# A change to a kernel

A Trainium2 kernel in raw Bass. Each change is traced through the code before it is run; then its result is given, and at the end why.

## The inputs

From the reference program:

~~~python
D_MODEL = 1024
BATCH = 1
SEQ = 512
DEPTH = 1
DEC_BATCH = 8
DEC_SEQ = 1
PAST_LEN = 2048
PAGE_SIZE = 128
MLA_HEADS = 16
Q_LORA = 384
KV_LORA = 256
NOPE_DIM = 64
ROPE_DIM = 32
V_DIM = 64
ROPE_THETA = 10000.0
Q_BLOCK = 128
SM_SCALE = 1.0 / math.sqrt(NOPE_DIM + ROPE_DIM)
SSM_EXPAND = 2
D_INNER = SSM_EXPAND * D_MODEL
SSM_HEAD_DIM = 64
SSM_HEADS = D_INNER // SSM_HEAD_DIM
SSM_GROUPS = 8
HEADS_PER_GROUP = SSM_HEADS // SSM_GROUPS
D_STATE = 128
CONV_W = 4
CONV_DIM = D_INNER + 2 * SSM_GROUPS * D_STATE
SSD_CHUNK = 128
D_FF = 4 * D_MODEL
EPS = 1e-6
IN_SPLITS = (Q_LORA, KV_LORA, ROPE_DIM, D_INNER, CONV_DIM, SSM_HEADS, D_MODEL, D_MODEL)
D_IN_PROJ = sum(IN_SPLITS)
kernel_name = "hybrid_mla_ssd_gated_decode_step"
~~~

The reference program's inputs, by name, type and shape:

~~~text
x_prompt: float32 [1, 512, 1024]
x_sample: float32 [8, 1, 1024]
cache_kv_latent: float32 [1, 160, 128, 256]
cache_k_rope: float32 [1, 160, 128, 32]
state_ssm: float32 [1, 8, 32, 64, 128]
state_conv: float32 [1, 8, 3, 4096]
page_table: int32 [8, 16]
w_in: float32 [1, 1024, 8896]
g_pre_mix: float32 [1, 1024]
g_q: float32 [1, 384]
w_uq: float32 [1, 384, 16, 96]
g_kv: float32 [1, 256]
w_uk: float32 [1, 256, 16, 64]
w_uv: float32 [1, 256, 16, 64]
w_conv: float32 [1, 4, 4096]
b_conv: float32 [1, 4096]
dt_bias: float32 [1, 32]
a_log: float32 [1, 32]
d_skip: float32 [1, 32]
g_ssm: float32 [1, 2048]
w_br_attn: float32 [1, 1024, 1024]
w_br_ssm: float32 [1, 2048, 1024]
w_out: float32 [1, 1024, 1024]
g_post_mix: float32 [1, 1024]
g_pre_mlp: float32 [1, 1024]
w_up: float32 [1, 1024, 4096]
w_down: float32 [1, 4096, 1024]
g_post_mlp: float32 [1, 1024]
~~~

## The kernel

This version passes the check below. Parts that the changes do not touch are left out, as marked.

~~~python
import numpy as np
import concourse.bass as bass
from concourse import mybir
from contextlib import ExitStack
F32 = mybir.dt.float32
F32R = mybir.dt.float32r
I32 = mybir.dt.int32
ALU = mybir.AluOpType
ACT = mybir.ActivationFunctionType
AX = mybir.AxisListType
P = 128
D_MODEL, SEQ, NB = 1024, 512, 8
T = SEQ + NB
# ... lines 14 to 23 left out
CHUNK = 128
NCH = SEQ // CHUNK
KT = D_MODEL // P
TOKT = 65
# ... lines 28 to 49 left out
LIN_N = LIN_F + KT
LIN_G = LIN_N + 2
LIN_H = LIN_G + 8 * 12
CH_C = len(PRE_CH)
CH_D = CH_C + len(FIRST_CH) + 7 * len(STEADY_CH) + len(LAST_CH)
CH_OV = CH_D + 2 * NB
CH_E = CH_OV + 2
CH_F = CH_E + KT
CH_G = CH_F + KT
N_CHUNKS = CH_G + 8 * 8
# ... lines 60 to 63 left out
        self.index, self.slot, self.turn = index, slot, turn
    def next(self):
        return Place(self.index + 1, 1 - self.slot, self.turn + self.slot)
def fixed(n):
    return Place(n, n % 2, n // 2)
def looped(base, per, i, k):
    return Place(i * per + (base + k), (base + k) % 2, i * (per // 2) + (base + k) // 2)
def c_place(base, first, steady, last, i, name):
    if isinstance(i, int) and i == 0:
        return fixed(base + first.index(name))
    start = base + len(first)
    if isinstance(i, int) and i == GROUPS:
        return fixed(start + 7 * len(steady) + last.index(name))
# ... lines 77 to 84 left out
    def link(self, ins):
        self.local += 1
        ins.then_inc(self.sem, 1)
        self.eng.wait_ge(self.sem, self.i * self.per + (self.base + self.local))
# ... lines 89 to 97 left out
SEMAPHORES = """w_loaded0 w_loaded1 w_split w_used w_hi_done dve_chain act_chain lin_done lin_free
    x_in consts_in ones_set pe_gate sp_gate act_gate exp_alog sq_x stat_done rstd_diag norm_val norm_hi act_ready
    dt_raw kpe_ready lat_sq sp_ln cs_ready rows_tr rows_ready kv_val kv_out kpe_out arena_free
    hist_in conv_out raw_act conv_acc conv_tanh xc_ready qbd_hi_s q_ready k_act v_act
    sdm_ready sdec_mm st_in0 st_in1 st_new st_out0 st_out1 scores max_bias exp_done prob_ready
    pt_done pt_ready pv_done o_ready csm_ready a_row a_seg a_exp b_ready y_done state_ready state_out
# ... lines 104 to 110 stand in the diff
                    ("gpostmlp", 8), ("dskip", 16), ("dtbias", 1), ("alog", 1), ("conv", 8 * 4 * 5)):
        SMALL[name] = (at, n)
        at += n
    return at
N_SMALL = _lay_small()
def build_layer(nc, d, o):
    ctx = ExitStack()
    with ctx:
# ... lines 119 to 122 left out
        w_stage = sb("w_stage", [P, 2, 1024])
        w_hi = sb("w_hi", [P, 2, 1024], F32R)
        w_lo = sb("w_lo", [P, 2, 1024], F32R)
# ... lines 126 to 167 left out
        def part(n, pat=None, **kw):
            v = arena[:, at[0]:at[0] + n]
            at[0] += n
            assert at[0] <= ARENA, at[0]
            return v.rearrange(pat, **kw) if pat else v
        x_sb = part(KT * T, "p (k t) -> p k t", k=KT)
        sq = part(KT * T, "p (k t) -> p k t", k=KT)
        lat = part(5 * T, "p (k t) -> p k t", k=5)
        dtw = part(5 * T, "p (k t) -> p k t", k=5)
        at[0] = 0
        raw = part(4 * RAWW, "p (k t) -> p k t", k=4)
        Kt = part(2 * T, "p (h t) -> p h t", h=2)
        xc = part(4 * CONVW, "p (k t) -> p k t", k=4)
        cacc_flat = part(2 * CONVW)
        cacc = cacc_flat.rearrange("p (k t) -> p k t", k=2)
        sC = cacc_flat[:, 0:NB * STATE].rearrange("p (b n) -> p b n", b=NB)
        sz = part(2 * T, "p (k t) -> p k t", k=2)
        yT = part(2 * T, "p (k t) -> p k t", k=2)
        state = part(256)
        sT = arena[:, at[0]:at[0] + 1024].rearrange("p (b n) -> p b n", b=NB)
        sqg = arena[:, at[0]:at[0] + 2 * T].rearrange("p (k t) -> p k t", k=2)
        seg = part(512, "p (h l) -> p h l", h=HPG)
        ecs = part(512, "p (h l) -> p h l", h=HPG)
        rtmp = arena[:, at[0]:at[0] + T]
        Mt = part(512, "p (h l) -> p h l", h=HPG)
        Cx = part(512, "p (h l) -> p h l", h=HPG)
        xdt = part(256)
        xdte = part(256)
        Brow = part(128)
        V = part(512, "p (c v) -> p c v", c=NCH)
        Pq = part(1024, "p (u s) -> p u s", u=2)
        PT = part(512)
        sS = part(2048, "p (t b n) -> p t b n", t=2, b=NB)
        Qt = part(2 * T, "p (h t) -> p h t", h=2)
        at[0] = 0
        kT0 = part(PAGES * 256, "p (j c) -> p j c", j=PAGES)
        kT1 = o_attn[:, :, :].rearrange("p k t -> p (k t)").rearrange("p (j c) -> p j c", j=PAGES)
        kr = part(PAGES * 256, "p (j c) -> p j c", j=PAGES)
        ropek = part(PAGES * PAGE, "p (j t) -> p j t", j=PAGES)
        Pexp = part(PAST + 4)
        PTs = part(256, "p (j h) -> p j h", j=PAGES)
        sga = part(KT * T, "p (k t) -> p k t", k=KT)
        tg = diag_flat
        ol_sb = diag_flat[0:16, 0:256]
        at[0] = 0
        x2 = part(KT * T, "p (k t) -> p k t", k=KT)
        etmp = arena[:, at[0]:at[0] + 2 * T].rearrange("p (k t) -> p k t", k=2)
# ... lines 215 to 220 stand in the diff
            a, _ = SMALL[name]
            return small[:, bass.ds(k + a, 1)] if not isinstance(k, int) else small[:, a + k:a + k + 1]
        def lin_cols(pl, lo=0, hi=P):
# ... lines 224 to 226 left out
        def at_g(ap3, g):
            if isinstance(g, int):
                return ap3[:, g, :]
            return ap3[:, bass.ds(g, 1), :].rearrange("p a b -> p (a b)")
# ... lines 231 to 236 left out
        S = {n: sem(n) for n in SEMAPHORES}
        block = ctx.enter_context(nc.Block())
        @block.sync
        def _(sp):
            def load_chunk(n, slot):
                sp.dma_start(w_stage[:, slot, :],
                             d["wall"][bass.ds(n, 1), :, :].rearrange("a p c -> p (a c)") if not isinstance(n, int)
                             else d["wall"][n, :, :]).then_inc(S[f"w_loaded{slot}"], 16)
            def next_chunk(n, slot):
                sp.wait_ge(S["w_split"], n - 1)
                load_chunk(n, slot)
            def stream(first, last):
                pairs = (last - first) // 2
                with sp.Fori(0, pairs) as i:
                    for j in range(2):
                        next_chunk(i * 2 + (first + j), (first + j) % 2)
                if (last - first) % 2:
                    next_chunk(last - 1, (last - 1) % 2)
            for k in range(4):
                sp.dma_start(x_sb[:, 2 * k:2 * k + 2, :], d["xT"][:, 2 * k:2 * k + 2, :]).then_inc(S["x_in"], 16)
# ... lines 257 to 281 left out
            with sp.Fori(1, NB // 2) as i:
# ... lines 283 to 289 left out
            sp.wait_ge(S["lin_free"], LIN_OV)
            for k in range(4):
                sp.dma_start(x2[:, 2 * k:2 * k + 2, :], d["xT"][:, 2 * k:2 * k + 2, :]).then_inc(S["x_again"], 16)
            stream(CH_F, N_CHUNKS)
            for k in range(KT):
                sp.wait_ge(S["y_val"], k + 1)
                sp.dma_start(o["yT"][:, k, :], mix[:, k, :]).then_inc(S["y_out"], 16)
# ... lines 297 to 307 stand in the diff
                if not isinstance(pl.index, int) or pl.index >= 2:
                    pe.wait_ge(S["lin_free"], pl.index - 1)
# ... lines 310 to 316 stand in the diff
                n = len(offs)
                first = True
# ... lines 319 to 324 stand in the diff
                                           r[:, hf * HALF:(hf + 1) * HALF],
                                           start=(k == 0 and p == 0), stop=(k == n - 1 and p == 2))
                            if first and opens:
                                open_chunk(ch, mm)
                            first = False
                mm.then_inc(S["lin_done"], 1)
            def act_rhs(n=KT):
                return [(act_hi[:, k, :], act_lo[:, k, :]) for k in range(n)]
            def mid_rhs(a, n):
                return [(mid_hi[:, k, :], mid_lo[:, k, :]) for k in range(a, a + n)]
            def statistics(out, src, n):
                for c in range(8):
                    for k in range(n):
                        mm = pe.matmul(out[:, c:c + 1], src[:, k, TOKT * c:TOKT * (c + 1)], ones[:, 0:1],
                                       start=(k == 0), stop=(k == n - 1))
                return mm
            def broadcast_stat(pl):
                free_slot(pl)
                for hf in range(2):
                    mm = pe.matmul(lin[:, pl.slot, hf, 0:HALF], ones[0:TOKT, :], diag[0:TOKT, 4 * hf:4 * hf + 4, :],
                                   start=True, stop=True)
                mm.then_inc(S["lin_done"], 1)
# ... lines 347 to 359 stand in the diff
            statistics(Pb[0:TOKT, 0, 0:8], sq[:, 3:5, :], 2).then_inc(S["stat_done"], 1)
            pe.wait_ge(S["rstd_diag"], 2)
            broadcast_stat(fixed(7))
# ... lines 363 to 365 left out
            for c in range(NCH):
                pe.transpose(Pb[:, 3, 32 * c:32 * c + 32], cs3[:, CHUNK * c:CHUNK * (c + 1)], ident[0:32, 0:32])
            for c in range(NCH):
                tr = pe.transpose(Pb[:, 3, 128 + 32 * c:160 + 32 * c], dtw[0:32, 0, CHUNK * c:CHUNK * (c + 1)],
                                  ident[0:32, 0:32])
            tr.then_inc(S["rows_tr"], 1)
            def group(i):
# ... lines 373 to 375 left out
                def project(name, between=None):
                    if has_in:
                        linear(c_lin(i, name), c_chunk(i, name), K8, act_rhs(), between=between)
# ... lines 379 to 382 left out
                def scores(u):
# ... lines 384 to 386 left out
                    pe.matmul(Pb[:, pb, 0:(q + 1) * P], Qt[0:96, h, q * P:(q + 1) * P], Kt[0:96, h, 0:(q + 1) * P],
                              start=True, stop=False)
                    pe.matmul(Pb[:, pb, q * P:(q + 1) * P], ident[:, :], amask[:, :],
                              start=False, stop=True).then_inc(S["scores"], 1)
                def transposes(u):
                    q, pb = u % 4, u % 2
                    pe.wait_ge(S["prob_ready"], g * 8 + (u + 1))
                    for j in range(q + 1):
                        tr = pe.transpose(Pb[:, 2, j * P:(j + 1) * P], Pq[:, pb, j * P:(j + 1) * P], ident[:, :])
                    tr.then_inc(S["pt_done"], 1)
                def values(u):
                    h, q, pb = u // 4, u % 4, u % 2
                    pe.wait_ge(S["pt_ready"], g * 8 + (u + 1))
                    for j in range(q + 1):
                        mm = pe.matmul(Pb[64 * h:64 * h + 64, pb, 0:P], V[:, j, 64 * h:64 * h + 64],
# ... lines 402 to 413 left out
                def scan_back(c):
# ... lines 415 to 417 left out
                    for h in range(HPG):
                        out = Pb[64 * (h % 2):64 * (h % 2) + 64, 3, P * (h // 2):P * (h // 2) + P]
# ... lines 420 to 422 left out
                    pe.matmul(Pb[:, 3, 256:512], Brow[:, :], xdte[:, :], start=True, stop=True
                              ).then_inc(S["y_done"], 1)
                pe.wait_ge(S["act_ready"], KT + 5)
                for h in range(2):
                    linear(c_lin(i, f"uq{h}"), c_chunk(i, "UQ"), [k * 256 + h * P for k in range(3)], mid_rhs(0, 3),
                           opens=(h == 0))
                ch = c_chunk(i, "UKV")
# ... lines 430 to 444 left out
                pe.wait_ge(S["lin_free"], c_lin(i, "uq1").index + 1)
# ... lines 446 to 465 left out
                pe.wait_ge(S["lin_free"], c_lin(i, "uv").index + 1)
# ... lines 467 to 489 left out
                statistics(Pb[0:TOKT, 2, 0:8], sqg, 2).then_inc(S["g_stat"], 1)
# ... lines 491 to 502 left out
            def row(i, odd):
# ... lines 504 to 515 left out
                for n in range(4):
                    for k in range(2):
                        pe.matmul(Pb[0:16, n, :], qlb[:, k, :], (kT0, kT1)[odd][:, 4 * n:4 * n + 4, k * P:(k + 1) * P],
                                  start=(k == 0), stop=False)
                    mm = pe.matmul(Pb[0:16, n, :], qpb[lo:lo + 32, :], ropek[lo:lo + 32, 4 * n:4 * n + 4, :],
                                   start=False, stop=True)
                mm.then_inc(S["sc_done"], 1)
                for j, name in enumerate(("ga", "gb")):
                    linear(pl_of(name), looped(CH_D, 4, i, 2 * odd + j), K8, act_rhs())
# ... lines 525 to 534 left out
                pe.wait_ge(S["lin_free"], pl_of("PT").index + 1)
# ... lines 536 to 544 left out
                pe.wait_ge(S["lin_free"], pl_of("OL").index + 1)
# ... lines 546 to 550 left out
            with pe.Fori(0, NB // 2) as i:
# ... lines 552 to 556 left out
            for pr in range(8):
                ch = fixed(CH_OV + pr // 4)
                if pr % 4 == 0:
                    pe.wait_ge(S["w_split"], ch.index + 1)
                for k in range(2):
# ... lines 562 to 564 left out
                    for n, (w, r) in enumerate(((w_hi, view[0]), (w_hi, view[1]), (w_lo, view[0]))):
                        mm = pe.matmul(lin[:, pl.slot, 0, 16 * pr:16 * pr + 16], w[:, ch.slot, off:off + P], r,
                                       start=(k == 0 and n == 0), stop=(k == 1 and n == 2))
                        if pr % 4 == 0 and k == 0 and n == 0:
                            open_chunk(ch, mm)
# ... lines 570 to 572 left out
            with pe.Fori(0, KT // 2) as i:
                for j in range(2):
                    linear(looped(LIN_E, 2, i, j), looped(CH_E, 2, i, j), K8, mid_rhs(0, KT))
            pe.wait_ge(S["mg_ready"], KT)
# ... lines 577 to 600 stand in the diff
                    up(lambda k: looped(la, 24, i, k), lambda k: looped(ca, 16, i, k))
                    down(lambda k: looped(la + 4, 24, i, k), lambda k: looped(ca + 4, 16, i, k), j, i * 2 + j)
            la, ca = LIN_G + 4 + 72, CH_G + 4 + 48
# ... lines 604 to 611 stand in the diff
        def _(act):
            chain = Chain(act, S["act_chain"])
            def done(pl):
                act.wait_ge(S["lin_done"], pl.index + 1)
            def round_chunk(ch):
                act.wait_ge(S[f"w_loaded{ch.slot}"], ch.turn * 16 + 16)
# ... lines 618 to 626 stand in the diff
            round_chunk(fixed(0))
            for k in range(KT):
                act.wait_ge(S["norm_val"], k + 1)
                act.activation(act_hi[:, k, :], sq[:, k, :], ACT.Copy).then_inc(S["norm_hi"], 1)
            round_chunk(fixed(1))
# ... lines 632 to 634 left out
            for k in range(5):
                round_chunk(fixed(2 + k))
                done(fixed(2 + k))
                act.activation(cols(sq[:, k, :]), lin_cols(fixed(2 + k)), ACT.Square).then_inc(S["lat_sq"], 1)
# ... lines 639 to 641 left out
            for k in range(5):
                act.wait_ge(S["norm_val"], KT + k + 1)
                act.activation(mid_hi[:, k, :], sq[:, k, :], ACT.Copy).then_inc(S["norm_hi"], 1)
            act.dma_start(o["kvT"], sq[:, 3:5, :]).then_inc(S["kv_out"], 16)
# ... lines 646 to 651 left out
            def group(i):
# ... lines 653 to 664 left out
                def raw_evac(k, between=None):
                    if has_in:
                        round_chunk(c_chunk(i, IN_LIN[k]).next())
                    if between:
                        between()
# ... lines 670 to 675 left out
                def z_evac():
                    for k in range(2):
                        pl = c_lin(i, f"z{k}")
                        if not has_rest:
                            round_chunk(c_chunk(i, f"z{k}").next())
# ... lines 681 to 683 left out
                def conv_tanh(k):
                    act.wait_ge(S["conv_acc"], i * 4 + (k + 1))
                    act.activation(xc[:, k, :], cacc[:, k % 2, :], ACT.Tanh).then_inc(S["conv_tanh"], 1)
                def finish_inputs():
                    if has_rest:
# ... lines 689 to 697 stand in the diff
                    for t in range(2):
                        if has_rest:
                            act.wait_ge(S[f"st_out{t}"], i * 16)
                        src = d["state"][:, bass.ds(i * 4 + 2 * t, 2), :, :] if has_rest \
                            else d["state"][:, 2 * t:2 * t + 2, :, :]
                        act.dma_start(sS[:, t], src.rearrange("b h p n -> (h p) b n")).then_inc(S[f"st_in{t}"], 16)
                if not has_rest:
# ... lines 705 to 711 stand in the diff
                    q, pb = u % 4, u % 2
                    act.wait_ge(S["max_bias"], g * 8 + (u + 1))
                    act.activation(Pq[:, pb, 0:(q + 1) * P], Pb[:, pb, 0:(q + 1) * P], ACT.Exp,
                                   bias=sm[:, 2 + pb:3 + pb], scale=SM_SCALE, accum_out=sm[:, 4 + pb:5 + pb]
                                   ).then_inc(S["exp_done"], 1)
                round_chunk(c_chunk(i, "UKV"))
# ... lines 718 to 724 left out
                round_chunk(c_chunk(i, "UKV").next())
# ... lines 726 to 735 left out
                def weights_out(u):
                    q = u % 4
                    act.wait_ge(S["pt_done"], g * 8 + (u + 1))
                    act.activation(PT[:, 0:(q + 1) * P], Pb[:, 2, 0:(q + 1) * P], ACT.Copy).then_inc(S["pt_ready"], 1)
                def output_out(u):
                    h, q, pb = u // 4, u % 4, u % 2
                    act.wait_ge(S["pv_done"], g * 8 + (u + 1))
                    act.activation(at_g(o_attn[64 * h:64 * h + 64], g)[:, q * P:(q + 1) * P],
                                   Pb[64 * h:64 * h + 64, pb, 0:P], ACT.Copy).then_inc(S["o_ready"], 1)
                for c in range(NCH):
# ... lines 746 to 756 left out
                    if c < NCH - 1:
                        raw_evac(c + 1, between=lambda: weights_out(u))
                    else:
                        if has_in:
                            round_chunk(c_chunk(i, "z1"))
                        weights_out(u)
                    output_out(u)
                    if has_in and c == NCH - 1:
                        round_chunk(c_chunk(i, "z1").next())
# ... lines 766 to 778 left out
                act.activation(sqg[:, :, :], yT[:, :, :], ACT.Square).then_inc(S["sqg_ready"], 1)
# ... lines 780 to 809 left out
            round_chunk(fixed(CH_D + 1))
            per = len(ROW_LIN)
            def row(b, last):
# ... lines 813 to 815 left out
                act.activation(Pexp[0:16, 0:PAST], Pb[0:16, :, :].rearrange("p a b -> p (a b)"), ACT.Exp,
# ... lines 817 to 821 left out
                act.activation(cols(at_g(sga, b)), lin_cols(pl_of("ga")), ACT.Tanh, scale=0.5
# ... lines 823 to 825 left out
                round_chunk(looped(CH_D, 2, b, 2))
                if not last:
# ... lines 828 to 830 left out
                    round_chunk(looped(CH_D, 2, b, 3))
            with act.Fori(0, NB - 1) as b:
                row(b, False)
            row(NB - 1, True)
            act.wait_ge(S["lin_free"], LIN_OV)
            act.activation(olat_hi[:, :], olat[:, :, :, :].rearrange("p k b h -> p (k b h)"), ACT.Copy
                           ).then_inc(S["olat_hi_s"], 1)
            round_chunk(fixed(CH_OV + 1))
            round_chunk(fixed(CH_E))
# ... lines 840 to 843 left out
            with act.Fori(0, KT // 2) as i:
                for j in range(2):
                    round_chunk(looped(CH_E, 2, i, j + 1))
                    act.wait_ge(S["mg_val"], i * 2 + (j + 1))
                    act.activation(at_g(act_hi, i * 2 + j), etmp[:, j, :], ACT.Copy).then_inc(S["mg_hi"], 1)
            with act.Fori(0, KT // 2) as i:
                for j in range(2):
                    pl = looped(LIN_F, 2, i, j)
                    round_chunk(looped(CH_F, 2, i, j + 1))
                    done(pl)
                    act.activation(cols(at_g(sq2, i * 2 + j)), lin_cols(pl), ACT.Square).then_inc(S["mix_sq"], 1)
            for k in range(KT):
                act.wait_ge(S["x2_val"], k + 1)
                act.activation(sq2[:, k, :], x2[:, k, :], ACT.Square).then_inc(S["x2_sq"], 1)
            for k in range(KT):
                act.wait_ge(S["h_val"], k + 1)
                act.activation(act_hi[:, k, :], mix[:, k, :], ACT.Copy).then_inc(S["h_hi"], 1)
            def up(lin_at, ch_at, blk_slot):
                for j in range(4):
                    pl = lin_at(j)
                    round_chunk(ch_at(j + 1))
                    done(pl)
                    act.activation(cols(relu[:, j % 2, :]), lin_cols(pl), ACT.Relu).then_inc(S["relu_a"], 1)
                    act.wait_ge(S["lin_free"], pl.index + 1)
                    act.activation(mid_hi[:, 4 * blk_slot + j, :], relu[:, j % 2, :], ACT.Copy
                                   ).then_inc(S["f_hi"], 1)
            def down(ch_at, n=4):
                for j in range(n):
                    round_chunk(ch_at(j + 1))
            up(lambda j: fixed(LIN_G + j), lambda j: fixed(CH_G + j), 0)
            with act.Fori(0, 3) as i:
                for j in range(2):
                    la, ca = LIN_G + 4 + 12 * j, CH_G + 4 + 8 * j
                    up(lambda k: looped(la, 24, i, k), lambda k: looped(ca, 16, i, k), 1 - j)
                    down(lambda k: looped(ca + 4, 16, i, k))
            ca = CH_G + 4 + 48
# ... lines 880 to 887 stand in the diff
            chain = Chain(dve, S["dve_chain"])
            link = chain.link
            def done(pl):
                dve.wait_ge(S["lin_done"], pl.index + 1)
            def inverse_rms(src, mean_scale, signal):
                ms, y, t = st[0:TOKT, 0, :], st[0:TOKT, 1, :], st[0:TOKT, 2, :]
                link(dve.tensor_scalar(ms, src, mean_scale, EPS, ALU.mult, ALU.add))
                link(dve.tensor_single_scalar(y.bitcast(I32), ms.bitcast(I32), 1, ALU.logical_shift_right))
                link(dve.tensor_scalar(y.bitcast(I32), y.bitcast(I32), -1.0, float(0x5f3759df), ALU.mult, ALU.add))
                for _ in range(3):
                    link(dve.tensor_tensor(t, y, y, ALU.mult))
                    link(dve.scalar_tensor_tensor(t, t, -0.5, ms, ALU.mult, ALU.mult))
                    link(dve.scalar_tensor_tensor(y, t, 1.5, y, ALU.add, ALU.mult))
                dve.tensor_tensor(diag[0:TOKT], repeat(ident[0:TOKT, 0:TOKT], 8), spread(y, TOKT), ALU.mult
                                  ).then_inc(signal, 1)
            def normed(n, src, gain, pl, val, hi_of, lo_of, s_val, s_hi, s_ready, base):
                done(pl)
                def low(k):
                    dve.wait_ge(s_hi, base + k + 1)
                    dve.tensor_tensor(lo_of(k), val(k), hi_of(k).bitcast(F32), ALU.subtract).then_inc(s_ready, 1)
# ... lines 908 to 913 left out
                dve.nop().then_inc(S["lin_free"], 1)
# ... lines 915 to 918 left out
            dve.wait_ge(S["consts_in"], 16 * 6)
            for name in ("conv", "gssm", "gpost"):
                a, n = SMALL[name]
# ... lines 922 to 927 stand in the diff
                   lambda k: act_hi[:, k, :], lambda k: act_lo[:, k, :],
                   S["norm_val"], S["norm_hi"], S["act_ready"], 0)
            done(fixed(1))
            link(dve.tensor_tensor(cols(x_sb[64:96, 7, :]), lin_cols(fixed(1), 96, 128), cols(ropet[96:128, :]), ALU.mult))
            link(dve.tensor_tensor(cols(Kt[64:96, 0, :]), lin_cols(fixed(1), 64, 96), cols(ropet[64:96, :]), ALU.mult))
            link(dve.tensor_tensor(Kt[64:96, 0, :], Kt[64:96, 0, :], x_sb[64:96, 7, :], ALU.add))
            dve.tensor_copy(Kt[64:96, 1, :], Kt[64:96, 0, :])
            dve.wait_ge(S["dt_raw"], 1)
            dve.tensor_copy(kpe_s[64:96, :], Kt[64:96, 0, SEQ:T]).then_inc(S["lin_free"], 1)
            for k in range(5):
                done(fixed(2 + k))
                dve.wait_ge(S["lat_sq"], k + 1)
                dve.tensor_copy(cols(lat[:, k, :]), lin_cols(fixed(2 + k))).then_inc(S["lin_free"], 1)
            dve.wait_ge(S["stat_done"], 2)
            inverse_rms(Pb[0:TOKT, 2, 8:16], 1.0 / Q_LORA, S["rstd_diag"])
            normed(3, lambda k: lat[:, k, :], lambda k: small_of("gq", k), fixed(7), lambda k: sq[:, k, :],
                   lambda k: mid_hi[:, k, :], lambda k: mid_lo[:, k, :],
                   S["norm_val"], S["norm_hi"], S["act_ready"], KT)
            dve.wait_ge(S["stat_done"], 3)
            inverse_rms(Pb[0:TOKT, 0, 0:8], 1.0 / KV_LORA, S["rstd_diag"])
            normed(2, lambda k: lat[:, 3 + k, :], lambda k: small_of("gkv", k), fixed(8), lambda k: sq[:, 3 + k, :],
                   lambda k: mid_hi[:, 3 + k, :], lambda k: mid_lo[:, 3 + k, :],
                   S["norm_val"], S["norm_hi"], S["act_ready"], KT + 3)
            dve.tensor_copy(ckv_s[:, :, :], sq[:, 3:5, SEQ:T])
            dve.wait_ge(S["sp_ln"], 1)
            x_, e_, u_, l_, m_ = [dtw[0:32, k, :] for k in range(5)]
            link(dve.tensor_scalar(u_, e_, 1.0, -1.0, ALU.add, ALU.add))
            link(dve.tensor_scalar(m_, u_, 0.0, None, ALU.is_equal))
            link(dve.tensor_tensor(u_, u_, m_, ALU.add))
            link(dve.tensor_tensor(l_, l_, m_, ALU.add))
# ... lines 958 to 960 left out
            link(dve.scalar_tensor_tensor(x_, x_, 0.0, l_, ALU.max, ALU.add))
# ... lines 962 to 964 left out
            for c in range(NCH):
                last = dve.tensor_tensor_scan(cs3[:, CHUNK * c:CHUNK * (c + 1)], m_[:, 0:CHUNK],
                                              u_[:, CHUNK * c:CHUNK * (c + 1)], 0.0, ALU.mult, ALU.add)
            last.then_inc(S["cs_ready"], 1)
            dve.wait_ge(S["rows_tr"], 1)
            dve.tensor_copy(rows[:, :, :, :].rearrange("p a c h -> p (a c h)"), Pb[:, 3, 0:256]
# ... lines 971 to 975 left out
            def group(i):
# ... lines 977 to 979 left out
                def raw_samples(k):
                    if has_in:
# ... lines 982 to 986 left out
                        dve.tensor_copy(raw[:, k, SAMP0 + 3:RAWW:4], lin[:, pl.slot, 1, HALF - NB:HALF]
                                        ).then_inc(S["lin_free"], 1)
                def z_gate():
                    for k in range(2):
                        dve.wait_ge(S["z_tanh"], i * 2 + (k + 1))
                        pl = c_lin(i, f"z{k}")
                        dve.scalar_tensor_tensor(cols(sz[:, k, :]), cols(sz[:, k, :]), 1.0, lin_cols(pl),
                                                 ALU.add, ALU.mult).then_inc(S["lin_free"], 1)
                def conv(k, half=None):
# ... lines 996 to 998 left out
                    if half != 1:
                        dve.wait_ge(S["lin_free"], c_lin(i, IN_LIN[k]).index + 1)
# ... lines 1001 to 1004 left out
                        link(dve.tensor_scalar(a, raw[:, k, 0:CONVW], tap(0), tap(4), ALU.mult, ALU.add))
                        link(dve.scalar_tensor_tensor(a, raw[:, k, 1:1 + CONVW], tap(1), a, ALU.mult, ALU.add))
                    if half != 0:
                        link(dve.scalar_tensor_tensor(a, raw[:, k, 2:2 + CONVW], tap(2), a, ALU.mult, ALU.add))
                        dve.scalar_tensor_tensor(a, raw[:, k, 3:3 + CONVW], tap(3), a, ALU.mult, ALU.add
                                                 ).then_inc(S["conv_acc"], 1)
                def silu(k):
                    dve.wait_ge(S["conv_tanh"], i * 4 + (k + 1))
                    dve.scalar_tensor_tensor(xc[:, k, :], xc[:, k, :], 1.0, cacc[:, k % 2, :], ALU.add, ALU.mult
                                             ).then_inc(S["xc_ready"], 1)
# ... lines 1015 to 1025 stand in the diff
                def masked_decay(c):
                    dve.tensor_tensor(csm[:, :, :], repeat(cs3[:, CHUNK * c:CHUNK * (c + 1)], HPG),
                                      spread(onehot, CHUNK), ALU.mult).then_inc(S["csm_ready"], 1)
                def row_max(u):
                    q, pb = u % 4, u % 2
                    dve.wait_ge(S["scores"], g * 8 + (u + 1))
                    link(dve.reduce_max(sm[:, pb:pb + 1], Pb[:, pb, 0:(q + 1) * P], AX.X))
# ... lines 1033 to 1040 left out
                def scan_front(c):
# ... lines 1042 to 1045 left out
                    link(dve.tensor_tensor(seg[:, :, :], lin[:, pl.slot, 0, :].rearrange("p (h l) -> p h l", h=HPG),
                                           spread(rows[:, 0, c, heads], CHUNK), ALU.subtract))
# ... lines 1048 to 1057 left out
                    dve.tensor_tensor(Mt[:, :, :], repeat(lin[:, pl.slot, 1, 384:512], HPG), seg[:, :, :], ALU.mult
                                      ).then_inc(S["lin_free"], 1)
# ... lines 1060 to 1063 left out
                def scan_back(c):
                    dve.wait_ge(S["y_done"], g * 4 + (c + 1))
                    for t in range(2):
                        y = dve.scalar_tensor_tensor(yT[:, t, CHUNK * c:CHUNK * (c + 1)],
                                                     xc[:, t, CHUNK * c:CHUNK * (c + 1)], small_of("dskip", g * 2 + t),
                                                     Pb[:, 3, P * t:P * (t + 1)], ALU.mult, ALU.add)
                    if c == 0:
                        dve.tensor_copy(state[:, :], Pb[:, 3, 256:512]).then_inc(S["state_ready"], 1)
# ... lines 1072 to 1076 left out
                    dve.tensor_tensor(state[:, :], state[:, :], Pb[:, 3, 256:512], ALU.add
# ... lines 1078 to 1082 left out
                for h in range(2):
# ... lines 1084 to 1087 left out
                    link(dve.tensor_tensor(Qt[64:96, h, :], Qt[64:96, h, :], rtmp[64:96, :], ALU.add))
                    dve.wait_ge(S["qbd_hi_s"], g * 2 + (h + 1))
                    dve.tensor_tensor(qbd_lo[64 * h:64 * h + 64, 8 * h:8 * h + 8],
                                      lin[0:64, pl.slot, 1, HALF - NB:HALF],
                                      qbd_hi[64 * h:64 * h + 64, 8 * h:8 * h + 8].bitcast(F32), ALU.subtract
                                      ).then_inc(S["lin_free"], 1)
# ... lines 1094 to 1098 left out
                dve.tensor_copy(cols(Kt[0:64, 1, :]), lin_cols(pl, 64, 128)).then_inc(S["lin_free"], 1)
# ... lines 1100 to 1102 left out
                dve.tensor_copy(V[:, 2:4, :], lin[:, pl.slot, 0, 256:512].rearrange("p (c v) -> p c v", c=2)
                                ).then_inc(S["lin_free"], 1)
# ... lines 1105 to 1109 left out
                cp.then_inc(S["lin_free"], 1)
# ... lines 1111 to 1123 left out
                for t in range(2):
                    link(dve.tensor_tensor(sT[:, :, :], bB, spread(dtx[:, t, :], STATE), ALU.mult))
                    dve.tensor_tensor(sS[:, t], sS[:, t], sT[:, :, :], ALU.add).then_inc(S["st_new"], 1)
                    dve.wait_ge(S["st_new"], g * 2 + (t + 1))
                dve.nop().then_inc(S["lin_free"], 1)
                raw_samples(0)
                row_max(0)
                def sample_y(t):
# ... lines 1132 to 1137 left out
                    if t == 1:
                        dve.nop().then_inc(S["lin_free"], 1)
# ... lines 1140 to 1179 left out
                dve.nop().then_inc(S["lin_free"], 1)
# ... lines 1181 to 1183 left out
                for m in range(8):
                    pl = c_lin(i, f"s{m}")
                    done(pl)
                    dve.tensor_tensor(cols(acc[:, m, :]), cols(acc[:, m, :]), lin_cols(pl), ALU.add
                                      ).then_inc(S["lin_free"], 1)
# ... lines 1189 to 1205 left out
            def row(i, odd):
# ... lines 1207 to 1216 left out
                link(dve.reduce_max(sms[0:16, 0:1], Pb[0:16, :, :].rearrange("p a b -> p (a b)"), AX.X))
# ... lines 1218 to 1220 left out
                dve.tensor_copy(Pexp[0:16, PAST:PAST + 1], lin[0:16, pl.slot, 0, 0:1]).then_inc(S["lin_free"], 1)
                dve.tensor_scalar(sms[0:16, 2:3], sms[0:16, 1:2], -SM_SCALE, None, ALU.mult).then_inc(S["s_bias"], 1)
                dve.wait_ge(S["s_exp"], b + 1)
                link(dve.tensor_tensor(sms[0:16, 4:5], sms[0:16, 3:4], Pexp[0:16, PAST:PAST + 1], ALU.add))
# ... lines 1225 to 1228 left out
                dve.nop().then_inc(S["lin_free"], 1)
                dve.wait_ge(S["gb_tanh"], b + 1)
                dve.scalar_tensor_tensor(at_g(acc, b), tg[:, :], 1.0, at_g(acc, b), ALU.add, ALU.mult
                                         ).then_inc(S["lin_free"], 1)
                pl = pl_of("PT")
                done(pl)
                dve.tensor_copy(PTs[:, :, :], lin[:, pl.slot, 0, 0:256].rearrange("p (j h) -> p j h", j=PAGES)
                                ).then_inc(S["lin_free"], 1)
                pl = pl_of("OL")
                done(pl)
                dve.wait_ge(S["lin_free"], pl_of("gb").index + 1)
                dve.tensor_scalar(ol_sb, lin[0:16, pl.slot, 0, 0:256], sms[0:16, 5:6], None, ALU.mult
                                  ).then_inc(S["lin_free"], 1)
# ... lines 1242 to 1244 left out
                for k in range(2):
                    ol = dve.scalar_tensor_tensor(olat[:, k, one, :].rearrange("p o h -> p (o h)"), pnb[:, :],
                                                  ckv_s[:, k, one], lin[:, pl.slot, 0, 16 * k:16 * k + 16],
                                                  ALU.mult, ALU.add)
                ol.then_inc(S["lin_free"], 1)
            with dve.Fori(0, NB // 2) as i:
# ... lines 1251 to 1255 left out
            dve.tensor_tensor(olat_lo[:, :], olat[:, :, :, :].rearrange("p k b h -> p (k b h)"),
                              olat_hi[:, :].bitcast(F32), ALU.subtract).then_inc(S["olat_ready"], 1)
            for h in range(2):
                dve.wait_ge(S["ov_hi"], h + 1)
                src = lin[64 * h:64 * h + 64, LIN_OV % 2, 0, 0:128].rearrange("p (k b h) -> p k b h", k=8, h=2)
                dve.tensor_tensor(mid_lo[64 * h:64 * h + 64, :, SEQ:T], src[:, :, :, h],
                                  mid_hi[64 * h:64 * h + 64, :, SEQ:T].bitcast(F32), ALU.subtract
                                  ).then_inc(S["ov_ready"], 1)
            dve.wait_ge(S["ov_ready"], 2)
            dve.nop().then_inc(S["lin_free"], 1)
            with dve.Fori(0, KT // 2) as i:
                for j in range(2):
# ... lines 1268 to 1270 left out
                    dve.scalar_tensor_tensor(cols(etmp[:, j, :]), cols(at_g(sga, m)), 1.0, lin_cols(pl),
                                             ALU.add, ALU.mult).then_inc(S["lin_free"], 1)
                    dve.wait_ge(S["lin_free"], pl.index + 1)
                    dve.tensor_tensor(etmp[:, j, :], etmp[:, j, :], at_g(acc, m), ALU.add).then_inc(S["mg_val"], 1)
                    dve.wait_ge(S["mg_hi"], i * 2 + (j + 1))
# ... lines 1276 to 1286 stand in the diff
            pl = fixed(LIN_N)
            done(pl)
            for k in range(KT):
                link(dve.scalar_tensor_tensor(cols(mix[:, k, :]), cols(mix[:, k, :]), small_of("gpost", k),
                                              lin_cols(pl), ALU.mult, ALU.mult))
                dve.tensor_tensor(x2[:, k, :], x2[:, k, :], mix[:, k, :], ALU.add).then_inc(S["x2_val"], 1)
            dve.nop().then_inc(S["lin_free"], 1)
            dve.wait_ge(S["n_stat"], 2)
            inverse_rms(Pb[0:TOKT, 0, 8:16], 1.0 / D_MODEL, S["n_diag"])
            normed(KT, lambda k: x2[:, k, :], lambda k: small_of("gpremlp", k), fixed(LIN_N + 1), lambda k: mix[:, k, :],
                   lambda k: act_hi[:, k, :], lambda k: act_lo[:, k, :], S["h_val"], S["h_hi"], S["h_ready"], 0)
            def up(lin_at, blk_slot, blk):
                for j in range(4):
                    pl = lin_at(j)
                    dve.wait_ge(S["relu_a"], blk * 4 + (j + 1))
                    dve.tensor_tensor(cols(relu[:, j % 2, :]), lin_cols(pl), cols(relu[:, j % 2, :]), ALU.mult
                                      ).then_inc(S["lin_free"], 1)
                    dve.wait_ge(S["f_hi"], blk * 4 + (j + 1))
# ... lines 1305 to 1316 stand in the diff
                    la = LIN_G + 4 + 12 * j
                    up(lambda k: looped(la, 24, i, k), 1 - j, i * 2 + (j + 1))
                    down(lambda k: looped(la + 4, 24, i, k))
# ... lines 1320 to 1326 stand in the diff
            done(pl)
            for k in range(KT):
                link(dve.scalar_tensor_tensor(cols(mix[:, k, :]), cols(acc[:, k, :]), small_of("gpostmlp", k),
                                              lin_cols(pl), ALU.mult, ALU.mult))
                dve.tensor_tensor(mix[:, k, :], mix[:, k, :], x2[:, k, :], ALU.add).then_inc(S["y_val"], 1)
# ... lines 1332 to 1336 left out
def weight_stream(w_in, w_uq, w_uk, w_uv, w_br_attn, w_br_ssm, w_out, w_up, w_down):
    b = np.cumsum([0, Q_LORA, KV_LORA, ROPE, D_INNER, CONV_DIM, SSM_HEADS, D_MODEL, D_MODEL])
    w = {n: w_in[:, b[k]:b[k + 1]] for k, n in enumerate(["q", "kv", "pe", "z", "xbc", "dt", "ga", "gb"])}
    wall = np.zeros((N_CHUNKS, P, 1024), np.float32)
# ... lines 1341 to 1390 left out
    def up(blk):
        for j in range(4):
            put(cols_of(w_up, (4 * blk + j) * P))
    def down(blk):
        for m in range(4):
            put(tiles(w_down[512 * blk:512 * blk + 512, 256 * m:256 * m + 256]))
# ... lines 1397 to 1403 left out
def lay_out(x):
# ... lines 1405 to 1409 left out
    ch = {"x0": 0, "x1": P}
# ... lines 1411 to 1475 left out
~~~

## The check

Each version is built for the chip and then run in the instruction-level simulator with its race detector on. The run must end, and the outputs must be finite and agree with the reference within bounds. A version can fail by a data race, a semaphore race, a deadlock, NaN or inf, wrong values, a read of memory that it has not written, or a refusal by the build. The simulator fills memory that was never written with NaN and refuses most reads of bytes that still belong to an earlier tile.

## Change 1, to the kernel above

~~~diff
--- before.py
+++ after.py
@@ -104,7 +104,7 @@
     yg_ready sqg_ready g_stat g_diag g_val g_hi g_ready z_tanh groups_over
     oa_hi oa_ready pg_k0 pg_k1 pg_r qb_ready sc_done s_bias s_exp  pn_ready ga_tanh gb_tanh
     olat_hi_s olat_ready ov_hi ov_ready mg_val mg_hi mg_ready
-    mix_sq x_again n_stat n_diag x2_val x2_sq h_val h_hi h_ready relu_a f_hi f_ready acc_sq y_val y_out""".split()
+    x_sum mix_sum x2_sum acc_sum mix_sq x_again n_stat n_diag x2_val x2_sq h_val h_hi h_ready relu_a f_hi f_ready acc_sq y_val y_out""".split()
 def _lay_small():
     at = 0
     for name, n in (("gpre", 8), ("gq", 3), ("gkv", 2), ("gssm", 16), ("gpost", 8), ("gpremlp", 8),
@@ -215,6 +215,7 @@
         mix = part(KT * T, "p (k t) -> p k t", k=KT)
         sq2 = part(KT * T, "p (k t) -> p k t", k=KT)
         relu = part(2 * T + 68)[:, 68:].rearrange("p (k t) -> p k t", k=2)
+        sqsum = part(T, "p (k t) -> p k t", k=1)
         lin = ctx.enter_context(nc.psum_tensor("lin", [P, 2, 2, 512], F32))
         Pb = ctx.enter_context(nc.psum_tensor("Pb", [P, 4, 512], F32))
         def small_of(name, k=0):
@@ -297,11 +298,23 @@
             sp.wait_ge(S["y_out"], 16 * KT)
         @block.gpsimd
         def _(pool):
-            with pool.Fori(0, N_CHUNKS // 2) as i:
-                for j in range(2):
-                    pool.wait_ge(S["w_hi_done"], i * 2 + (j + 1))
-                    pool.tensor_tensor(w_lo[:, j, :], w_stage[:, j, :], w_hi[:, j, :].bitcast(F32), ALU.subtract
-                                       ).then_inc(S["w_split"], 1)
+            def split(first, last):
+                with pool.Fori(0, (last - first) // 2) as i:
+                    for j in range(2):
+                        slot = (first + j) % 2
+                        pool.wait_ge(S["w_hi_done"], i * 2 + (first + j + 1))
+                        pool.tensor_tensor(w_lo[:, slot, :], w_stage[:, slot, :], w_hi[:, slot, :].bitcast(F32),
+                                           ALU.subtract).then_inc(S["w_split"], 1)
+            split(0, CH_G + 2 - CH_G % 2)
+            pool.wait_ge(S["n_stat"], 1)
+            for k in range(KT):
+                pool.wait_ge(S["x2_sq"], k + 1)
+                if k == 0:
+                    pool.tensor_copy(sqsum[:, 0, :], sq2[:, 0, :]).then_inc(S["x2_sum"], 1)
+                else:
+                    pool.wait_ge(S["x2_sum"], k)
+                    pool.tensor_tensor(sqsum[:, 0, :], sqsum[:, 0, :], sq2[:, k, :], ALU.add).then_inc(S["x2_sum"], 1)
+            split(CH_G + 2 - CH_G % 2, N_CHUNKS)
         @block.tensor
         def _(pe):
             def free_slot(pl):
@@ -310,7 +323,7 @@
             def open_chunk(ch, first_matmul):
                 if not isinstance(ch.index, int) or ch.index >= 1:
                     first_matmul.then_inc(S["w_used"], 1)
-            def linear(pl, ch, offs, rhs, opens=True, between=None):
+            def linear(pl, ch, offs, rhs, opens=True, between=None, rhs_ready=None):
                 if opens:
                     pe.wait_ge(S["w_split"], ch.index + 1)
                 free_slot(pl)
@@ -319,6 +332,8 @@
                 for k, (off, (rh, rl)) in enumerate(zip(offs, rhs)):
                     if between and k == 3 * n // 4:
                         between()
+                    if rhs_ready:
+                        pe.wait_ge(rhs_ready, k + 1)
                     for w, r, p in ((w_hi, rh, 0), (w_hi, rl, 1), (w_lo, rh, 2)):
                         for hf in range(2):
                             mm = pe.matmul(lin[:, pl.slot, hf, 0:HALF], w[:, ch.slot, off:off + P],
@@ -347,13 +362,12 @@
             K8 = [k * P for k in range(KT)]
             pe.wait_ge(S["ones_set"], 1)
             pe.wait_ge(S["consts_in"], 16 * 6)
-            pe.wait_ge(S["sq_x"], 2)
-            statistics(Pb[0:TOKT, 2, 0:8], sq, KT).then_inc(S["stat_done"], 1)
+            pe.wait_ge(S["x_sum"], 1)
+            statistics(Pb[0:TOKT, 2, 0:8], sq, 2).then_inc(S["stat_done"], 1)
             pe.wait_ge(S["rstd_diag"], 1)
             broadcast_stat(fixed(0))
-            pe.wait_ge(S["act_ready"], KT)
             for k in range(6):
-                linear(fixed(1 + k), fixed(k), K8, act_rhs())
+                linear(fixed(1 + k), fixed(k), K8, act_rhs(), rhs_ready=S["act_ready"] if k == 0 else None)
             pe.wait_ge(S["lat_sq"], 3)
             statistics(Pb[0:TOKT, 2, 8:16], sq[:, 0:3, :], 3).then_inc(S["stat_done"], 1)
             pe.wait_ge(S["lat_sq"], 5)
@@ -577,24 +591,23 @@
             with pe.Fori(0, KT // 2) as i:
                 for j in range(2):
                     linear(looped(LIN_F, 2, i, j), looped(CH_F, 2, i, j), K8, act_rhs())
-            pe.wait_ge(S["mix_sq"], KT)
-            statistics(Pb[0:TOKT, 0, 0:8], sq2, KT).then_inc(S["n_stat"], 1)
+            pe.wait_ge(S["mix_sum"], KT)
+            statistics(Pb[0:TOKT, 0, 0:8], sqsum, 1).then_inc(S["n_stat"], 1)
             pe.wait_ge(S["n_diag"], 1)
             broadcast_stat(fixed(LIN_N))
-            pe.wait_ge(S["x2_sq"], KT)
-            statistics(Pb[0:TOKT, 0, 8:16], sq2, KT).then_inc(S["n_stat"], 1)
+            pe.wait_ge(S["x2_sum"], KT)
+            statistics(Pb[0:TOKT, 0, 8:16], sqsum, 1).then_inc(S["n_stat"], 1)
             pe.wait_ge(S["n_diag"], 2)
             broadcast_stat(fixed(LIN_N + 1))
-            pe.wait_ge(S["h_ready"], KT)
-            def up(lin_at, ch_at):
+            def up(lin_at, ch_at, first=False):
                 for j in range(4):
-                    linear(lin_at(j), ch_at(j), K8, act_rhs())
+                    linear(lin_at(j), ch_at(j), K8, act_rhs(), rhs_ready=S["h_ready"] if first and j == 0 else None)
             def down(lin_at, ch_at, blk_slot, blk):
                 pe.wait_ge(S["f_ready"], blk * 4 + 4)
                 for m in range(8):
                     linear(lin_at(m), ch_at(m // 2), [k * 256 + (m % 2) * P for k in range(4)],
                            mid_rhs(4 * blk_slot, 4), opens=(m % 2 == 0))
-            up(lambda j: fixed(LIN_G + j), lambda j: fixed(CH_G + j))
+            up(lambda j: fixed(LIN_G + j), lambda j: fixed(CH_G + j), first=True)
             with pe.Fori(0, 3) as i:
                 for j in range(2):
                     la, ca = LIN_G + 4 + 12 * j, CH_G + 4 + 8 * j
@@ -604,8 +617,8 @@
             up(lambda k: fixed(la + k), lambda k: fixed(ca + k))
             down(lambda k: fixed(la + 4 + k), lambda k: fixed(ca + 4 + k), 0, 6)
             down(lambda k: fixed(la + 12 + k), lambda k: fixed(ca + 8 + k), 1, 7)
-            pe.wait_ge(S["acc_sq"], KT)
-            statistics(Pb[0:TOKT, 0, 0:8], sq2, KT).then_inc(S["n_stat"], 1)
+            pe.wait_ge(S["acc_sum"], KT)
+            statistics(Pb[0:TOKT, 0, 0:8], sqsum, 1).then_inc(S["n_stat"], 1)
             pe.wait_ge(S["n_diag"], 3)
             broadcast_stat(fixed(LIN_H))
         @block.scalar
@@ -618,9 +631,9 @@
                 if not (isinstance(ch.index, int) and ch.index < 2):
                     act.wait_ge(S["w_used"], ch.index - 1)
                 act.activation(w_hi[:, ch.slot, :], w_stage[:, ch.slot, :], ACT.Copy).then_inc(S["w_hi_done"], 1)
-            for k in range(2):
+            for k in range(4):
                 act.wait_ge(S["x_in"], 16 * 4)
-                act.activation(sq[:, 4 * k:4 * k + 4, :], x_sb[:, 4 * k:4 * k + 4, :], ACT.Square
+                act.activation(sq[:, 2 * k:2 * k + 2, :], x_sb[:, 2 * k:2 * k + 2, :], ACT.Square
                                ).then_inc(S["sq_x"], 1)
             act.wait_ge(S["consts_in"], 16 * 6)
             act.activation(ahead[:, :], small_of("alog")[0:32, :], ACT.Exp).then_inc(S["exp_alog"], 1)
@@ -689,9 +702,6 @@
                         conv_tanh(2)
                         round_chunk(c_chunk(i, "SB").next())
                         conv_tanh(3)
-                    else:
-                        for k in range(4):
-                            conv_tanh(k)
                     act.wait_ge(S["lin_free"], c_lin(i, "c").index + 1)
                     act.dma_start(o["convT"][bass.ds(i, 1)].rearrange("a p k c -> p (a k) c") if has_rest
                                   else o["convT"][0], raw[:, :, SEQ:RAWW]).then_inc(S["conv_out"], 16)
@@ -705,7 +715,10 @@
                     history()
                     for k in range(4):
                         raw_evac(k)
+                        if k:
+                            conv_tanh(k - 1)
                     z_evac()
+                    conv_tanh(3)
                     finish_inputs()
                     return
                 def exponent(u):
@@ -880,8 +893,8 @@
             up(lambda k: fixed(LIN_G + 76 + k), lambda k: fixed(ca + k), 1)
             down(lambda k: fixed(ca + 4 + k))
             down(lambda k: fixed(ca + 8 + k), 3)
-            act.wait_ge(S["lin_free"], LIN_H)
             for k in range(KT):
+                act.wait_ge(S["lin_free"], LIN_H - KT + k + 1)
                 act.activation(sq2[:, k, :], acc[:, k, :], ACT.Square).then_inc(S["acc_sq"], 1)
         @block.vector
         def _(dve):
@@ -922,6 +935,12 @@
                 link(dve.tensor_scalar(small[:, a:a + n], small[:, a:a + n], 0.5, None, ALU.mult))
             dve.wait_ge(S["exp_alog"], 1)
             link(dve.tensor_scalar(ahead[:, :], ahead[:, :], -1.0, None, ALU.mult))
+            for k in range(1, 4):
+                dve.wait_ge(S["sq_x"], k + 1)
+                add = dve.tensor_tensor(sq[:, 0:2, :], sq[:, 0:2, :], sq[:, 2 * k:2 * k + 2, :], ALU.add)
+                if k < 3:
+                    link(add)
+            add.then_inc(S["x_sum"], 1)
             dve.wait_ge(S["stat_done"], 1)
             inverse_rms(Pb[0:TOKT, 2, 0:8], 1.0 / D_MODEL, S["rstd_diag"])
             normed(KT, lambda k: x_sb[:, k, :], lambda k: small_of("gpre", k), fixed(0), lambda k: sq[:, k, :],
@@ -1015,11 +1034,10 @@
                 if not has_rest:
                     for k in range(4):
                         raw_samples(k)
-                    z_gate()
-                    for k in range(4):
                         if k:
                             silu(k - 1)
                         conv(k)
+                    z_gate()
                     silu(3)
                     return
                 onehot = ident[0:32, bass.ds(g * 4, 4)]
@@ -1276,11 +1294,15 @@
                     dve.tensor_tensor(at_g(act_lo, m), etmp[:, j, :], at_g(act_hi, m).bitcast(F32), ALU.subtract
                                       ).then_inc(S["mg_ready"], 1)
             dve.memset(acc[:, :, :], 0.0)
+            link(dve.memset(sqsum[:, 0, :], 0.0))
             with dve.Fori(0, KT // 2) as i:
                 for j in range(2):
                     pl = looped(LIN_F, 2, i, j)
                     dve.wait_ge(S["mix_sq"], i * 2 + (j + 1))
                     dve.tensor_copy(cols(at_g(mix, i * 2 + j)), lin_cols(pl)).then_inc(S["lin_free"], 1)
+                    dve.tensor_tensor(sqsum[:, 0, :], sqsum[:, 0, :], at_g(sq2, i * 2 + j), ALU.add
+                                      ).then_inc(S["mix_sum"], 1)
+                    dve.wait_ge(S["mix_sum"], i * 2 + (j + 1))
             dve.wait_ge(S["n_stat"], 1)
             inverse_rms(Pb[0:TOKT, 0, 0:8], 0.25 / D_MODEL, S["n_diag"])
             dve.wait_ge(S["x_again"], 16 * 4)
@@ -1305,12 +1327,24 @@
                     dve.tensor_tensor(mid_lo[:, 4 * blk_slot + j, :], relu[:, j % 2, :],
                                       mid_hi[:, 4 * blk_slot + j, :].bitcast(F32), ALU.subtract
                                       ).then_inc(S["f_ready"], 1)
-            def down(lin_at):
+            def square_sum(k):
+                dve.wait_ge(S["acc_sq"], k + 1)
+                if k == 0:
+                    dve.tensor_copy(sqsum[:, 0, :], sq2[:, 0, :]).then_inc(S["acc_sum"], 1)
+                else:
+                    dve.tensor_tensor(sqsum[:, 0, :], sqsum[:, 0, :], sq2[:, k, :], ALU.add
+                                      ).then_inc(S["acc_sum"], 1)
+                dve.wait_ge(S["acc_sum"], k + 1)
+            def down(lin_at, last=False):
                 for m in range(8):
                     pl = lin_at(m)
                     done(pl)
                     dve.tensor_tensor(cols(acc[:, m, :]), cols(acc[:, m, :]), lin_cols(pl), ALU.add
                                       ).then_inc(S["lin_free"], 1)
+                    if last and m:
+                        square_sum(m - 1)
+                if last:
+                    square_sum(7)
             up(lambda j: fixed(LIN_G + j), 0, 0)
             with dve.Fori(0, 3) as i:
                 for j in range(2):
@@ -1320,7 +1354,7 @@
             la = LIN_G + 76
             up(lambda k: fixed(la + k), 1, 7)
             down(lambda k: fixed(la + 4 + k))
-            down(lambda k: fixed(la + 12 + k))
+            down(lambda k: fixed(la + 12 + k), last=True)
             dve.wait_ge(S["n_stat"], 3)
             inverse_rms(Pb[0:TOKT, 0, 0:8], 1.0 / D_MODEL, S["n_diag"])
             pl = fixed(LIN_H)
~~~

### Trace

1. The hunks in order:
 - Semaphore list: x_sum, mix_sum, x2_sum and acc_sum are added.
 - Arena: `sqsum = part(T)` follows relu.
 - Pool: the single loop becomes `split(0, CH_G + 2 - CH_G % 2)`, then eight adds behind n_stat and x2_sq, then a second split.
 - PE `linear` gains `rhs_ready`, a wait per k.
 - PE head: waits x_sum, statistics over 2 tiles, act_ready per k.
 - PE tail: mix_sum and x2_sum gate one-tile statistics on sqsum, h_ready is waited per k, and acc_sum gates the last statistics.
 - ACT: four squares of two tiles; first-group conv_tanh is interleaved with raw_evac; acc squares wait on lin_free per tile.
 - DVE: x adds into sq[0:2]; first-group order changes; memset of sqsum and mix adds; `square_sum` in the last down.

2. Arena space and aliasing. x2, mix and sq2 take 3*4160 = 12480 floats and relu takes 1108, so sqsum is 13588..14108. The row layout is 4096+4096+2048+2052+256+4160 = 16708 floats, and it passed the same assert, so there is room. sga starts at 12548, so sqsum lies on sga tile 2. The last reader of sga is the DVE etmp loop, which precedes the memset on DVE, and each trip there waits on lin_free after that read. No clash.

3. Head sums. ACT raises sq_x to 4. DVE waits 2, 3, 4 for k = 1, 2, 3, with the first two adds linked, and the last add raises x_sum. The k=1 add also reads sq[0:2]; its wait of sq_x >= 2 covers both ACT writes, since ACT is FIFO and the count is cumulative. DVE first needs exp_alog, which ACT issues after the four squares with nothing of DVE's in between. It closes.

4. `rhs_ready` at the head: k = 0..7 waits act_ready 1..8. The first linear of chunk 0 therefore ends with all eight ready, and later linears need no wait. The same holds for h_ready 1..8 at LIN_G.

5. First group. ACT: raw 0, raw 1, tanh 0, raw 2, tanh 1, raw 3, tanh 2, z, tanh 3. DVE: samples 0, conv 0, samples 1, silu 0, conv 1, and so on. Does silu 0 wait on something behind conv 1? It needs conv_tanh 1, which ACT issues after raw 1 and which needs conv_acc 1 from conv 0. Tanh 3 needs conv 3, which precedes z_gate on DVE. z_evac needs PE's z results; PE's order there is not printed, but it is not changed either. No cycle shows.

6. Parity of CH_G for the Pool split. The old Pool loop did `pool.Fori(0, N_CHUNKS // 2)` with two increments each. PE's last down uses chunk ca+11 with ca = CH_G+52, which is CH_G+63 = N_CHUNKS-1, and it waits `pe.wait_ge(S["w_split"], ch.index + 1)` = N_CHUNKS. Had N_CHUNKS been odd, the old count would have stopped at N_CHUNKS-1 and the passing version would have hung. So N_CHUNKS is even, and CH_G = N_CHUNKS-64 is even. The first split therefore runs to CH_G+2 and includes chunk CH_G+1.

7. Last trip of the first split: i = CH_G/2, j = 1, so slot 1 and `pool.wait_ge(S["w_hi_done"], ...)` with CH_G+2. When does ACT produce that value? ACT rounds chunks one ahead. Its CH_E loop ends at CH_E+8 = CH_F. Its CH_F loop `round_chunk(looped(CH_F, 2, i, j + 1))` ends, at i=3, j=1, at CH_F+8 = CH_G. That leaves w_hi_done at CH_G+1. The next round is in `up`, `round_chunk(ch_at(j + 1))` = CH_G+1, placed after the x2_sq loop and after the loop with `act.wait_ge(S["h_val"], k + 1)`. No round lies between those printed, contiguous loops.

8. Can h_val come without the Pool? h_val comes from DVE's second `normed`, which follows `dve.wait_ge(S["n_stat"], 2)` and n_diag. PE raises n_stat to 2 only after `pe.wait_ge(S["x2_sum"], KT)`. x2_sum is raised only by Pool, in the loop after the first split. Pool stands at w_hi_done >= CH_G+2. The cycle is Pool -> ACT round of CH_G+1 -> h_val -> DVE n_stat 2 -> PE x2_sum 8 -> Pool.

9. Could ACT run ahead another way? ACT is a strict FIFO engine by the Trainium skill's PSUM page, and its h_val wait sits in its own stream before the round. Even if moved, that round waits `act.wait_ge(S["w_used"], ch.index - 1)` = CH_G, which needs PE to open chunk CH_G, itself after broadcast_stat(LIN_N + 1). Both edges close the cycle. The old Pool loop merely sat at that chunk while PE read the ACT squares through x2_sq directly.

10. Earlier stages reach this point. Mix sums: memset is linked; trips wait mix_sq 1..8 and mix_sum 1..8, each add using the `link`-like wait before the next. PE gets mix_sum 8 and n_stat goes to 1. Mix's `lin_free` count is unchanged, so LIN_F ends normally.

11. Tail, briefly: acc tile k has its final add at lin_free = LIN_H-8+k+1, matching ACT's wait. square_sum trails by one tile, and the sqsum overwrite there follows n_stat 2. Pool's overwrite of sqsum is behind n_stat 1, so PE has read it. Operands on Pool are all SBUF, so they are legal.

12. Weighing: steps 2 to 5, 10 and 11 show no fault. Steps 6 to 9 give a wait cycle that holds on every schedule, since Pool's split reaches one chunk further than ACT has rounded before the x2 statistics. The forecast is that the run stops with Pool, PE, ACT and DVE waiting on each other around the second n_stat.

Verdict before the run: it deadlocks (chance of passing: 4 in 100).

### Result

The version deadlocked.

~~~text
DeadlockException: Deadlock detected!
simulate(): machine quiescent with 58 timeline(s) still parked — deadlock:
  core 0 I-10047: parked on SemWait { wait: SyncWait { sync_type: semaphore, id: 102, ant_name: Some("w_split"), wait_mode: sem_ge_reg, wait_value: None, wait_reg: Some("SP_tmp_1605") }, receive_overhead_ns: 0 }
  core 0 I-1655: parked on SemWait { wait: SyncWait { sync_type: semaphore, id: 104, ant_name: Some("w_hi_done"), wait_mode: sem_ge_reg, wait_value: None, wait_reg: Some("Pool_tmp_1652") }, receive_overhead_ns: 35 }
  core 0 I-4267: parked on SemWait { wait: SyncWait { sync_type: semaphore, id: 196, ant_name: Some("x2_sum"), wait_mode: sem_ge_imm, wait_value: Some(8), wait_reg: None }, receive_overhead_ns: 29 }
[cut]
~~~

## Trying a fix

Steps 7 and 8 found it: I-1655 is Pool at `w_hi_done`, I-4267 is PE at `x2_sum` 8, I-10047 is SP at `w_split`; the rest is cut. The first split must end at CH_G. The same slip recurs: `square_sum(0)` at m = 1 precedes ACT's last round, so it needs lag two.

~~~diff
--- before.py
+++ after.py
@@ -306,5 +306,5 @@
                         pool.tensor_tensor(w_lo[:, slot, :], w_stage[:, slot, :], w_hi[:, slot, :].bitcast(F32),
                                            ALU.subtract).then_inc(S["w_split"], 1)
-            split(0, CH_G + 2 - CH_G % 2)
+            split(0, CH_G)
             pool.wait_ge(S["n_stat"], 1)
             for k in range(KT):
@@ -315,5 +315,5 @@
                     pool.wait_ge(S["x2_sum"], k)
                     pool.tensor_tensor(sqsum[:, 0, :], sqsum[:, 0, :], sq2[:, k, :], ALU.add).then_inc(S["x2_sum"], 1)
-            split(CH_G + 2 - CH_G % 2, N_CHUNKS)
+            split(CH_G, N_CHUNKS)
         @block.tensor
         def _(pe):
@@ -1342,7 +1342,8 @@
                     dve.tensor_tensor(cols(acc[:, m, :]), cols(acc[:, m, :]), lin_cols(pl), ALU.add
                                       ).then_inc(S["lin_free"], 1)
-                    if last and m:
-                        square_sum(m - 1)
+                    if last and m >= 2:
+                        square_sum(m - 2)
                 if last:
+                    square_sum(6)
                     square_sum(7)
             up(lambda j: fixed(LIN_G + j), 0, 0)
~~~

Pool's first part now needs `w_hi_done` CH_G, and ACT reaches CH_G+1; CH_G is even. In the tail, ACT rounds CH_G+63 before any acc square and waits for `w_used` CH_G+62, which PE raises at m = 4 after DVE frees m = 2. Starting the sums at m = 2 breaks that second cycle. All eight tiles are still summed. The risk left is an aliasing race in the reordered first group, whose waits are partly unprinted. Chance of passing: 84 in 100.

The patched version passed the check.

The run confirms that no deadlock or race is left under the check; it was not run on a chip. The patch cures both cycles. "It needs lag two" overstates: spreading ACT's last three rounds among its squares would do as well. "Must end at CH_G" holds for a split in pairs. The closing sums start one tile later, and the rest of the change stays.

## Why change 1 failed

Each queue takes its waits in program order, so a wait may ask only for counts that others reach without the work that stands behind it in its own queue. The rule comes from the code. Before the change PE waited on `x2_sq` directly, and in the last `down` DVE waited only for `lin_done` before each `lin_free`. The same rule binds DVE's wait inside the last `down`. A chip would hang too, since its engines also block on semaphores (not run).

The trace in hindsight. The forecast of a deadlock was right; steps 6 to 8 decided it, and their semaphore and chunk counts hold. Step 1's "eight adds" are one copy and seven adds. Step 8's "DVE's second `normed`" is a wrong label: three `normed` calls are printed before the one with `gpremlp`; the edge it names is right. Step 11's "square_sum trails by one tile" is true of the order but does not close the tail, and step 12's "10 and 11 show no fault" is false for 11. ACT has `down(lambda k: fixed(ca + 8 + k), 3)` before any `acc_sq`, while DVE would stand in `square_sum(0)` after m = 1, short of the free of m = 2 that PE's opening of ca+10 needs. That is a second certain cycle, hidden by the first; the failing run does not show it. The patched version removes it by a lag of two tiles. Step 5 left PE's z order open on left-out lines; the patched version keeps that order and passed, so no deadlock lies there.

To carry over. When work is inserted into an engine's in-order stream beside a look-ahead pipeline, compare the last count waited for before it with the last count the producer can reach without the new work. Do the same for every place where the change makes a consumer wait on a queue that also runs ahead.
